# A change to a kernel

A Trainium2 kernel in Tile. Each change is traced through the code before it is run; then its result is given, and at the end why.

## The inputs

From the reference program:

~~~python
D_MODEL = 1024
BATCH = 1
SEQ = 256
DEPTH = 2
GRID_W = 64
CTX_LEN = 256
WIN_H = 8
WIN_W = 16
HD_A = 64
H_A = D_MODEL // 2 // HD_A
H_B = 4
DV_B = D_MODEL // 2 // H_B
DK_B = DV_B // 2
MLSTM_CHUNK = 64
HD_C = 128
H_C = D_MODEL // HD_C
KV_C = max(H_C // 4, 1)
Q_BLOCK = 128
ROPE_THETA = 10000.0
N_EXPERTS = 16
N_GROUPS = 4
EXP_PER_GROUP = N_EXPERTS // N_GROUPS
TOP_K = 2
D_FF_EXPERT = D_MODEL // 2
N_EVEN = (DEPTH + 1) // 2
N_ODD = DEPTH // 2
D_MIX = H_A * HD_A + H_B * DV_B
SIZES_EVEN = (H_A * HD_A, H_A * HD_A, H_A * HD_A,
              H_B * DK_B, H_B * DK_B, H_B * DV_B, H_B * DV_B, 4 * H_B)
D_IN_EVEN = sum(SIZES_EVEN)
SIZES_ODD = (H_C * HD_C, KV_C * HD_C, KV_C * HD_C)
D_IN_ODD = sum(SIZES_ODD)
EPS = 1e-6
NEG_BIG = -1e30
N_HEADS = 8
HEAD_DIM = 128
N_KV_HEADS = 2
ROPE_FRACTION_DIV = 4
ROPE_THETA_2 = 500000.0
IDX_HEADS = 8
IDX_DIM = 64
TOPK_MAX = 256
CONF_WIDTH = D_MODEL
CONF_KERNEL = 31
SC_WIDTH = D_MODEL
SC_KERNEL = 3
FFN_DIM = 2816
def setup_inputs(seed=0):
    out = dict(first_inputs(seed))
    for name, value in second_inputs(seed + 1).items():
        if name != "x":
            out[name + "_2"] = value
    return out
def setup_inputs(seed=0):
    import zlib
    import numpy as np
    out = dict(_drawn_inputs(seed))
    spreads = {}
    factors = {'na_q_norm_g': 8.0,
     'na_k_norm_g': 7.615,
     'na_rpb': 8.0,
     'gqa_q_norm_g': 5.25,
     'gqa_k_norm_g': 5.199,
     'q_norm_g_2': 5.98,
     'k_norm_g_2': 5.862,
     'conf_conv_b_2': 4.98,
     'conf_ln_b_2': 8.0,
     'ffn_conv_b_2': 4.958}
    for name, (base, spread) in spreads.items():
        noise = np.random.default_rng([zlib.crc32(name.encode()), seed]).standard_normal(out[name].shape)
        drawn = base * np.exp(spread * noise) if base else spread * noise
        out[name] = __import__('jax').numpy.asarray(drawn.astype(out[name].dtype))
    for name, factor in factors.items():
        out[name] = (out[name] * factor).astype(out[name].dtype)
    return out
~~~

## The kernel

This version passes the check below. Parts that the changes do not touch are left out, as marked.

~~~python
from contextlib import ExitStack
import numpy as np
import concourse.bass as bass
import concourse.tile as tile
from concourse import mybir
F32 = mybir.dt.float32
F32R = mybir.dt.float32r
BF = mybir.dt.bfloat16
I32 = mybir.dt.int32
AF = mybir.ActivationFunctionType
ALU = mybir.AluOpType
AX = mybir.AxisListType
PSUM = bass.MemoryType.PSUM
P = 128
D = 1024
KD = D // P
EPS = 1e-6
BIG = 1e30
PICKED = -3.0e38
class Core:
    def __init__(self, tc, ctx, ins):
        self.tc, self.nc, self.ins = tc, tc.nc, ins
        nc = self.nc
        pool = lambda name, bufs, **kw: ctx.enter_context(tc.tile_pool(name=name, bufs=bufs, **kw))
        self.between = None
        self.tmp_pool = lambda name: tc.tile_pool(name=name, bufs=1, reuse_waits="tile")
        self.const = pool("const", 1)
# ... lines 28 to 37 left out
        self.ident = c.tile([P, P], F32, name="ident")
        nc.sync.dma_start(self.ident, ins["c_ident"])
        self.identb = c.tile([P, P], BF, name="identb")
        nc.vector.tensor_copy(self.identb, self.ident)
        self.ones = c.tile([P, P], F32, name="ones")
        nc.gpsimd.memset(self.ones, 1.0)
        self.mhalf = c.tile([P, 64], F32, name="mhalf")
        nc.gpsimd.memset(self.mhalf, -0.5)
    def h_tiles(self, T):
        return tuple(self.hpool.tile([P, KD, T], F32R, name=n, tag=n) for n in ("hh", "hl"))
    def acc(self, name="acc"):
        return self.acc_p.tile([P, 512], F32, name=name, tag="acc")
    def ps(self, name="ps"):
        return self.ps_p.tile([P, 512], F32, name=name, tag="ps")
    def raw(self, more=None):
        self.turn = (self.turn + 1) % (self.RAW + (self.MORE if more else 0))
        if self.turn < self.RAW:
            return self.raw_p.tile([P, 2, 512], F32, name="raw", tag="raw")
        return more.tile([P, 2, 512], F32, name="rawm", tag="rawm", bufs=self.MORE)
    def load(self, src, n):
        raw = self.raw()
        self.nc.sync.dma_start(raw[:, :, :n], src.rearrange("(k p) n -> p k n", p=P))
        return raw
    def split_w(self, raw, n=512):
        nc = self.nc
        h = self.wh_p.tile([P, 2, 512], F32R, name="wh", tag="wh")
        l = self.wl_p.tile([P, 2, 512], F32R, name="wl", tag="wl")
        with self.tc.high_priority():
            nc.scalar.copy(h[:, :, :n], raw[:, :, :n])
            nc.vector.tensor_tensor(l[:, :, :n], raw[:, :, :n], h[:, :, :n], op=ALU.subtract)
        return h, l
    def chunks(self, w, n, raws=None):
        for k in range(0, w.shape[0] // P, 2):
            raw = raws.pop(0) if raws else self.load(w[k * P:(k + 2) * P, :], n)
            yield (k, *self.split_w(raw, n))
            if self.between:
                self.between()
    def mm3(self, out, a, b, start, stop):
        nc = self.nc
        nc.tensor.matmul(out, a[0], b[0], start=start, stop=False, skip_group_check=True)
        nc.tensor.matmul(out, a[0], b[1], start=False, stop=False, skip_group_check=True)
        nc.tensor.matmul(out, a[1], b[0], start=False, stop=stop, skip_group_check=True)
    def lin_tok(self, x, w, n, tiles, outs, raws=None):
        nk = w.shape[0] // P
        for k0, h, l in self.chunks(w, n, raws):
            for t, out in zip(tiles, outs):
                for k in range(2):
                    a = [v[:, k0 + k, t * P:(t + 1) * P] for v in x]
                    self.mm3(out, a, (h[:, k, :n], l[:, k, :n]), k0 + k == 0, k0 + k == nk - 1)
    def lin_feat(self, x, w, n, T, out, t0=0, raws=None):
        nk = w.shape[0] // P
        for k0, h, l in self.chunks(w, n, raws):
            for j in range(n // P):
                o, first = out(j)
                for k in range(2):
                    a = (h[:, k, j * P:(j + 1) * P], l[:, k, j * P:(j + 1) * P])
                    b = [v[:, k0 + k, t0:t0 + T] for v in x]
                    self.mm3(o, a, b, first and k0 + k == 0, k0 + k == nk - 1)
    def lin_feat2(self, x, w, n, raws=None):
        banks = [self.acc().rearrange("p (j t) -> p j t", j=2) for _ in range(n // 256)]
        self.lin_feat(x, w, n, 256, lambda j: (banks[j // 2][:, j % 2, :], j % 2 == 0), raws=raws)
        return banks
    def split(self, h, l, src, scale=None):
        nc = self.nc
        if scale is None:
            nc.scalar.copy(h, src)
            nc.vector.tensor_tensor(l, src, h, op=ALU.subtract)
        else:
            nc.scalar.activation(h, src, AF.Copy, scale=scale)
            nc.vector.scalar_tensor_tensor(l, src, scale, h, op0=ALU.mult, op1=ALU.subtract)
    def transpose(self, out, in_):
        n = in_.partition_size() if hasattr(in_, "partition_size") else in_.shape[0]
        self.nc.tensor.transpose(out, in_, self.ident[:n, :n])
    def rsqrt_small(self, out, ms, n):
        self.nc.gpsimd.tensor_tensor(out, ms, self.mhalf[:, :n], op=ALU.pow)
class Stats:
    def __init__(self, c):
        self.c = c
        self.tot = c.st_p.tile([P, 512], F32, name="tot", tag="st")
        self.fresh = True
        self.left = {}
    def add(self, i, x):
        c, nc = self.c, self.c.nc
        _, n, w = x.shape
        sq = c.const.tile([P, 512], F32, name="sq", tag="sq", bufs=3)
# ... lines 123 to 131 left out
    def rstd(self, i, n=1):
        c, nc = self.c, self.c.nc
        assert not any(self.left[i + j] for j in range(2 * n))
        r = c.const.tile([P, 4], F32, name="rstd", tag="rstd", bufs=2)
# ... lines 136 to 145 left out
NQ, NKV, NI = 1024, 256, 584
O_KV = NQ
O_I = NQ + 2 * NKV
O_A = O_I + NI
O_C = O_A + 2048
O_G = O_C + 3072
FF = 2816
NF = FF // P
TAPS = 31
def cols2():
    at, n = {}, 0
    for name, w in (("n1", 8), ("cw", 8 * TAPS), ("cb", 8), ("lg", 8), ("lb", 8), ("sw", 24), ("n2", 8),
                    ("fw", 3 * 2 * NF), ("fb", 2 * NF)):
        at[name] = (n, w)
        n += w
    return at, n
def block2_layer(c, L, x, w, st):
    nc, tc = c.nc, c.tc
    T = 256
    at, ncol = cols2()
    split = at["n2"][0]
    def tmp(shape=(P, 2, T), name="t2"):
        return s.tile(list(shape), F32, name=name, tag="t2", bufs=6)
    def tma(shape=(P, 2, T), name="ta"):
        return s.tile(list(shape), F32, name=name, tag="ta", bufs=7)
    def norm_split(gname, st):
        hh = s.tile([P, KD, T], F32R, name="hh")
        hl = s.tile([P, KD, T], F32R, name="hl")
        r = st.rstd(0)[0]
        for k in range(KD):
            t = s.tile([P, T], F32, name="nt", tag="nt", bufs=3)
            nc.vector.scalar_tensor_tensor(t, x[:, k, :], g(gname, k), r, op0=ALU.mult, op1=ALU.mult)
            c.split(hh[:, k, :], hl[:, k, :], t)
        return hh, hl
    with ExitStack() as ctx:
        s = ctx.enter_context(c.tmp_pool(name=f"b2_{L}"))
        col = s.tile([P, split], F32, name="col")
        nc.sync.dma_start(col, w["cols"][:, :split])
        g = lambda name, i: col[:, at[name][0] + i:at[name][0] + i + 1]
        gqk = s.tile([P, 2, P], F32, name="gqk")
        nc.sync.dma_start(gqk, w["qkg"])
        h = norm_split("n1", st)
        W = w["w_in"]
        cw2 = s.tile([P, 8 * TAPS], F32, name="cw2")
        nc.vector.tensor_scalar(cw2, col[:, at["cw"][0]:at["cw"][0] + 8 * TAPS], 0.5, None, op0=ALU.mult)
        conf = s.tile([P, 8, T], F32, name="conf")
        aps = []
        def conv_in(j):
# ... lines 194 to 200 left out
            for b in range(2):
                tg = tmp()
                nc.scalar.activation(tg, ga[b], AF.Tanh, scale=0.5)
                ap = s.tile([P, 2, T + TAPS - 1], F32, name="ap", tag="ap", bufs=4)
# ... lines 205 to 208 left out
        qk = s.tile([P, 2, 10, P], F32, name="qk")
        v = s.tile([P, 2, 256], F32, name="v")
        ix = s.tile([P, 2, NI], F32, name="ix")
        ms = s.tile([P, 2, 10], F32, name="ms")
        rs = s.tile([P, 2, 10], F32, name="rs")
        def qk_heads(ps, t, h0, n, gi):
            sq = tma((P, 4, P))
            pv = ps[:, :n * P].rearrange("p (h d) -> p h d", d=P)
            nc.scalar.activation(sq[:, :n, :], pv, AF.Square)
            m = ms[:, t, h0:h0 + n]
            nc.vector.tensor_reduce(m, sq[:, :n, :], axis=AX.X, op=ALU.add)
            nc.vector.tensor_scalar(m, m, 1.0 / P, EPS, op0=ALU.mult, op1=ALU.add)
            c.rsqrt_small(rs[:, t, h0:h0 + n], m, n)
            for i in range(n):
                nc.vector.scalar_tensor_tensor(qk[:, t, h0 + i, :], pv[:, i, :], rs[:, t, h0 + i:h0 + i + 1],
                                               gqk[:, gi, :], op0=ALU.mult, op1=ALU.mult)
# ... lines 225 to 239 left out
        for (xv, nh, half, off) in ((ix[:, :, :576].rearrange("p t (h d) -> p t h d", d=64), 9, 8, 64),
# ... lines 241 to 243 left out
            for t in range(2):
                ta, tb = tma((P, 10, 32)), tma((P, 10, 32))
                bc = lambda a: a.unsqueeze(1).to_broadcast((P, nh, a.shape[-1]))
                xr = xv[:, t, :nh, :2 * half]
                A, B = ta[:, :nh, :2 * half], tb[:, :nh, :2 * half]
# ... lines 249 to 252 left out
        iw = s.tile([P, 2, 8], F32, name="iw")
        nc.vector.tensor_scalar(iw, ix[:, :, 576:584], 8.0 ** -0.5 * 64.0 ** -0.5, None, op0=ALU.mult)
        iqT = s.tile([P, 4, T], F32, name="iqT")
        ikT = s.tile([P, T], F32, name="ikT")
# ... lines 257 to 267 left out
        maskb = s.tile([P, 2, T], BF, name="maskb")
        for t in range(2):
            n = (t + 1) * P
            sc = s.tile([P, T], F32, name="sc", tag="sc", bufs=1)
            for hd in range(8):
# ... lines 273 to 278 left out
                nc.vector.scalar_tensor_tensor(sc[:, :n], rel[:, :n], iw[:, t, hd:hd + 1],
                                               c.caus[:, t, :n] if hd == 0 else sc[:, :n],
                                               op0=ALU.mult, op1=ALU.add)
            top = s.tile([P, 8], F32, name="top", tag="top", bufs=2)
            for r in range(8):
                nc.vector.max(top, sc[:, :n])
                nc.vector.match_replace(sc[:, :n], top, sc[:, :n], PICKED)
            nc.vector.tensor_scalar(sc[:, :n], sc[:, :n], PICKED, BIG, op0=ALU.is_equal, op1=ALU.mult)
            nc.vector.scalar_tensor_tensor(maskb[:, t, :n], sc[:, :n], -BIG, c.caus[:, t, :n],
                                           op0=ALU.add, op1=ALU.add)
        qT = s.tile([P, 8, T], F32, name="qT")
        kT = s.tile([P, 2, T], F32, name="kT")
        for t in range(2):
            for j in range(3):
                ps = c.ps()
                n = 4 if j < 2 else 2
                for i in range(n):
                    c.transpose(ps[:, i * P:(i + 1) * P], qk[:, t, 4 * j + i, :])
                dst = qT[:, 4 * j:4 * j + 4, t * P:(t + 1) * P] if j < 2 else kT[:, :, t * P:(t + 1) * P]
                nc.scalar.copy(dst, ps[:, :n * P].rearrange("p (i q) -> p i q", q=P))
        scale = P ** -0.5
        for t in range(2):
            n = (t + 1) * P
            for hp in range(4):
# ... lines 303 to 308 left out
                mx = s.tile([P, 2], F32, name="mx", tag="mx", bufs=2)
                nc.vector.tensor_reduce(mx, ps[:, :, :n], axis=AX.X, op=ALU.max)
                nc.vector.tensor_scalar(mx, mx, -scale, None, op0=ALU.mult)
                sm = s.tile([P, 2], F32, name="sm", tag="sm", bufs=2)
# ... lines 313 to 332 left out
        sch = s.tile([P, 8, T], F32R, name="sch", tag="bh")
        scl = s.tile([P, 8, T], F32R, name="scl", tag="bl")
        for j in range(2):
# ... lines 336 to 343 left out
            for b in range(2):
                cx = s.tile([P, 2, T + 2], F32, name="cx", tag="cx", bufs=1)
# ... lines 346 to 357 left out
        mg = s.tile([P, 8, T], F32, name="mg")
        def gates(i):
            out = []
            for j in range(2):
                c0 = O_G + i * 1024 + j * 512
                ba = c.lin_feat2(h, W[:, c0:c0 + 512], 512)
                gt = s.tile([P, 4, T], F32, name="gt", tag="gt", bufs=2)
                for b in range(2):
                    nc.scalar.activation(gt[:, 2 * b:2 * b + 2, :], ba[b], AF.Tanh, scale=0.5)
                out.append(gt)
            return out
        def branch(gt, xs, wt, first):
            for j in range(2):
                ba = c.lin_feat2(xs, wt[:, j * 512:(j + 1) * 512], 512)
                for b in range(2):
                    k = 4 * j + 2 * b
                    gk = gt[j][:, 2 * b:2 * b + 2, :]
                    if first:
                        nc.vector.scalar_tensor_tensor(mg[:, k:k + 2, :], gk, 1.0, ba[b], op0=ALU.add, op1=ALU.mult)
                    else:
                        t_ = tmp()
                        nc.vector.scalar_tensor_tensor(t_, gk, 1.0, ba[b], op0=ALU.add, op1=ALU.mult)
                        nc.vector.tensor_tensor(mg[:, k:k + 2, :], mg[:, k:k + 2, :], t_, op=ALU.add)
        gt = gates(2)
        branch(gt, (sch, scl), w["w_sc_out"], True)
        oh = s.tile([P, 8, T], F32R, name="oh", tag="bh")
        ol = s.tile([P, 8, T], F32R, name="ol", tag="bl")
# ... lines 385 to 388 left out
        for k in range(8):
            y = conf[:, k, :]
            for tap in range(TAPS):
                wv = cw2[:, k * TAPS + tap:k * TAPS + tap + 1]
                src = aps[k // 2][:, k % 2, tap:tap + T]
                if tap == 0:
                    nc.scalar.activation(y, src, AF.Identity, bias=g("cb", k), scale=wv)
                else:
                    nc.vector.scalar_tensor_tensor(y, src, wv, y, op0=ALU.mult, op1=ALU.add)
        tot = c.ps("tot")
        for k in range(KD):
            nc.tensor.matmul(tot[:, :T], c.ones, conf[:, k, :], start=k == 0, stop=k == KD - 1)
        mu = s.tile([P, T], F32, name="mu", tag="nt", bufs=3)
# ... lines 402 to 408 left out
        ch = s.tile([P, 8, T], F32R, name="ch", tag="bh")
        cl = s.tile([P, 8, T], F32R, name="cl", tag="bl")
        for k in range(KD):
            t_ = s.tile([P, T], F32, name="nt", tag="nt", bufs=3)
# ... lines 413 to 418 left out
        mh = s.tile([P, 8, T], F32R, name="mh", tag="bh")
        ml = s.tile([P, 8, T], F32R, name="ml", tag="bl")
        for k in range(0, KD, 2):
            c.split(mh[:, k:k + 2, :], ml[:, k:k + 2, :], mg[:, k:k + 2, :], scale=0.5)
        st = Stats(c)
# ... lines 424 to 429 left out
    with ExitStack() as ctx:
        s = ctx.enter_context(c.tmp_pool(name=f"f2_{L}"))
        col = s.tile([P, ncol - split], F32, name="col")
        nc.sync.dma_start(col, w["cols"][:, split:])
        g = lambda name, i: col[:, at[name][0] - split + i:at[name][0] - split + i + 1]
        h = norm_split("n2", st)
        fh = s.tile([P, NF, T], F32R, name="fh")
        fl = s.tile([P, NF, T], F32R, name="fl")
        def conv(ps, dst, f0):
            u = s.tile([P, 2, T + 2], F32, name="u", tag="u", bufs=2)
            nc.gpsimd.memset(u[:, :, :2], 0.0)
            nc.scalar.copy(u[:, :, 2:], ps)
            for i in range(2):
                f = f0 + i
                nc.scalar.activation(dst[:, i, :], ps[:, i, :], AF.Identity, bias=g("fb", f), scale=g("fw", 3 * f + 2))
                for tap in (1, 0):
                    nc.vector.scalar_tensor_tensor(dst[:, i, :], u[:, i, tap:tap + T], g("fw", 3 * f + tap),
                                                   dst[:, i, :], op0=ALU.mult, op1=ALU.add)
        for j0 in range(0, NF, 4):
            n = min(4, NF - j0) * P
            c0 = j0 * P
            gs = []
            ba = c.lin_feat2(h, w["w_up"][:, c0:c0 + n], n)
            for b in range(n // 256):
                t_ = s.tile([P, 2, T], F32, name="ga", tag="ga", bufs=4)
# ... lines 455 to 457 left out
            for b in range(n // 256):
                va = s.tile([P, 2, T], F32, name="va", tag="va", bufs=2)
                conv(ba[b], va, NF + j0 + 2 * b)
                th = s.tile([P, 2, T], F32, name="fth", tag="fth", bufs=2)
# ... lines 462 to 464 left out
                c.split(fh[:, k:k + 2, :], fl[:, k:k + 2, :], th)
        st = Stats(c) if L == 0 else None
        for j in range(2):
            ba = c.lin_feat2((fh, fl), w["w_down"][:, j * 512:(j + 1) * 512], 512)
# ... lines 469 to 474 left out
def block2_consts(c, pool):
    nc = c.nc
    c.rope2 = pool.tile([P, 2, 96], F32, name="rope2")
    nc.sync.dma_start(c.rope2, c.ins["c_rope2"])
    c.caus = pool.tile([P, 2, 256], F32, name="caus")
    nc.sync.dma_start(c.caus, c.ins["c_caus"])
def to_feature_major(c, xt, x, st, i0):
    nc = c.nc
    for t in range(2):
        for j in range(2):
            ps = c.ps()
            for i in range(4):
                c.transpose(ps[:, i * P:(i + 1) * P], xt[:, t, (4 * j + i) * P:(4 * j + i + 1) * P])
            xv = x[:, 4 * j:4 * j + 4, t * P:(t + 1) * P]
            nc.vector.tensor_copy(xv, ps.rearrange("p (i q) -> p i q", q=P))
            st.add(i0 + t, xv)
def to_token_major(c, pool, x, t0, dst):
    nc = c.nc
    for t in range(2):
        xt = pool.tile([P, D], F32, name="xt", tag="xt", bufs=3)
        for j in range(2):
            ps = c.ps()
            for i in range(4):
                c.transpose(ps[:, i * P:(i + 1) * P], x[:, 4 * j + i, t0 + t * P:t0 + (t + 1) * P])
            nc.vector.tensor_copy(xt[:, 4 * j * P:(4 * j + 4) * P], ps)
        nc.sync.dma_start(dst[t * P:(t + 1) * P, :], xt)
E_IN = 3088
NEG_START = -3.0e38
def silu_cols(c):
    nc = c.nc
    cs = c.b1.tile([P, KD, 32], F32, name="cs")
    nc.gpsimd.memset(cs, 0.0)
    cv = c.b1.tile([P, KD, 2], F32, name="cv")
    nc.sync.dma_start(cv, c.ins["c_both"])
    th = c.b1.tile([P, KD, 2], F32, name="cth")
    nc.scalar.activation(th, cv, AF.Tanh, scale=0.5)
    nc.vector.tensor_scalar(th, th, 0.5, 0.5, op0=ALU.mult, op1=ALU.add)
    nc.vector.tensor_tensor(cs[:, :, :2], th, cv, op=ALU.mult)
    c.cs = cs
class Mods:
    def __init__(self, c, L):
        self.c, self.L = c, L
        self.m = c.b1.tile([P, 48, 2], F32, name=f"mod{L}")
        self.b = c.b1.tile([P, 48], F32, name=f"adab{L}")
        c.nc.sync.dma_start(self.b, c.ins[f"adab_{L}"])
    def part(self, sc, bank, slots=()):
        c, nc = self.c, self.c.nc
        w = c.ins["ada_w"][self.L]
        o = bank()
        for k in range(KD):
            src = w[k * P:(k + 1) * P, sc * 2048:(sc + 1) * 2048].rearrange("p (g n) -> p g n", g=4)
            raw = slots[k] if k in slots else [c.raw(), c.raw()]
            for a in range(2):
                nc.sync.dma_start(raw[a], src[:, 2 * a:2 * a + 2, :])
            for g in range(4):
                nc.tensor.matmul(o[32 * g:32 * g + 32, :], c.cs[:, k, :], raw[g // 2][:, g % 2, :], start=k == 0,
                                 stop=k == KD - 1, skip_group_check=True)
            if k < KD - 1:
                yield
        row = c.const.tile([P, 512], F32, name="adarow", tag="sq", bufs=3)
        nc.scalar.copy(row, o)
        pt = c.ps("adat")
        for j in range(4):
            c.transpose(pt[:, j * P:(j + 1) * P], row[:, j * P:(j + 1) * P])
        src = pt.rearrange("p (j g r) -> p g j r", g=4, r=32)[:, :, :, 0:2]
        dst = self.m[:, 16 * sc:16 * sc + 16, :].rearrange("p (g j) r -> p g j r", g=4)
        bias = self.b[:, 16 * sc:16 * sc + 16].rearrange("p (g j) -> p g j", g=4)
        for r in range(2):
            nc.vector.tensor_tensor(dst[:, :, :, r], src[:, :, :, r], bias, op=ALU.add)
        yield
    def col(self, i, k, r):
        return self.m[:, 8 * i + k, r:r + 1]
    def scale(self, name, i, gain):
        nc = self.c.nc
        a = self.c.b1.tile([P, KD, 2], F32, name=f"{name}{self.L}")
        for r in range(2):
            nc.vector.scalar_tensor_tensor(a[:, :, r], self.m[:, 8 * i:8 * i + 8, r], 1.0, gain,
                                           op0=ALU.add, op1=ALU.mult)
        return a
def modulate(c, s, segs, A, mods, shift, put):
    for k in range(KD):
        for i, (x, r, rstd) in enumerate(segs):
            t = s.tile([P, 256], F32, name="nt", tag="nt", bufs=3)
            c.nc.vector.scalar_tensor_tensor(t, x[:, k, :], A[:, k, r:r + 1], rstd, op0=ALU.mult, op1=ALU.mult)
            put(i, k, t, mods.col(shift, k, r))
def modulate_split(c, s, segs, A, mods, h):
    nc = c.nc
    def put(i, k, t, b):
        hv, lv = (v[:, k, 256 * i:256 * i + 256] for v in h)
        nc.scalar.activation(hv, t, AF.Identity, bias=b)
        nc.vector.scalar_tensor_tensor(lv, t, b, hv, op0=ALU.add, op1=ALU.subtract)
    modulate(c, s, segs, A, mods, 0, put)
def modulate_normed(c, s, segs, A, mods, h):
    nc = c.nc
    for k, (xn, r, t0) in ((k, seg) for k in range(KD) for seg in segs):
        hv, lv = (v[:, k, t0:t0 + 256] for v in h)
        a, b = A[:, k, r:r + 1], mods.col(0, k, r)
        nc.scalar.activation(hv, xn[:, k, :], AF.Identity, bias=b, scale=a)
        t = s.tile([P, 256], F32, name="nt", tag="nt", bufs=2)
        nc.vector.tensor_scalar(t, xn[:, k, :], a, b, op0=ALU.mult, op1=ALU.add)
        nc.vector.tensor_tensor(lv, t, hv, op=ALU.subtract)
def softmax_rows(c, s, pr, ps, n, scale):
    nc = c.nc
    mx = s.tile([P, 1], F32, name="mx", tag="mx", bufs=4)
    nc.vector.tensor_reduce(mx, ps[:, :n], axis=AX.X, op=ALU.max, negate=True)
    if scale != 1.0:
        nc.vector.tensor_scalar(mx, mx, scale, None, op0=ALU.mult)
    sm = s.tile([P, 1], F32, name="sm", tag="sm", bufs=4)
    nc.scalar.activation(pr[:, :n], ps[:, :n], AF.Exp, bias=mx, scale=scale, accum_out=sm)
    nc.vector.reciprocal(sm, sm)
    nc.vector.tensor_scalar(pr[:, :n], pr[:, :n], sm, None, op0=ALU.mult)
def even_mixer(c, s, h, xl, xc, mods, ada):
    nc, ins = c.nc, c.ins
    W = ins["even_w_in"]
    c.between = lambda: ada(1, 24)
    t4 = lambda shape, name="t4": s.tile(list(shape), F32, name=name, tag="t4", bufs=3)
    t2 = lambda shape, name="t2": s.tile(list(shape), F32, name=name, tag="t2", bufs=7)
    cst = s.tile([P, 4], F32, name="ecst")
    nc.sync.dma_start(cst, ins["e_cols"])
    gqs = s.tile([P, 1], F32, name="gqs")
    nc.vector.tensor_scalar(gqs, cst[:, 0:1], 0.125, None, op0=ALU.mult)
    tri = s.tile([P, 2, P], F32, name="tri")
    nc.sync.dma_start(tri, ins["c_tri"])
    rev = s.tile([P, P], F32, name="rev")
    nc.sync.dma_start(rev, ins["c_rev"])
    mqk = s.tile([P, 4, 512], F32, name="mqk", tag="mqk")
    banks = [c.acc() for _ in range(4)]
    c.lin_feat(h, W[:, 1536:2048], 512, 512, lambda j: (banks[j], True))
    for j in range(4):
        nc.scalar.activation(mqk[:, j, :], banks[j], AF.Copy, scale=0.125 if j < 2 else 1.0)
    wg = t4((P, KD, P))
    nc.sync.dma_start(wg, ins["e_wg"])
    wgh, wgl = (s.tile([P, KD, P], F32R, name=n, tag="t4", bufs=3) for n in ("wgh", "wgl"))
# ... lines 608 to 611 left out
    G = t2((P, 512))
# ... lines 613 to 626 left out
    R = 64
# ... lines 628 to 632 left out
    nc.scalar.activation(e1, e1, AF.Ln, bias=c.ones[:R, 0:1])
    nc.vector.scalar_tensor_tensor(fr, fr, 0.0, e1, op0=ALU.min, op1=ALU.subtract)
    F = t2((P, 512))[:R]
    nc.gpsimd.memset(e1, 1.0)
# ... lines 637 to 640 left out
    M = t2((P, 512))[:R]
    nc.vector.tensor_tensor_scan(M, u, u, NEG_START, op0=ALU.max, op1=ALU.max)
    nc.vector.tensor_scalar(nM, M, -1.0, None, op0=ALU.mult)
    nc.vector.tensor_tensor(F, F, M, op=ALU.add)
    nc.scalar.activation(em, F, AF.Exp, scale=-1.0)
    gq = s.tile([P, 4, 3, 8], F32, name="gq")
# ... lines 647 to 656 left out
    nMr = s.tile([8, 512], F32, name="nMr")
# ... lines 658 to 661 left out
    mv = s.tile([P, 4, 4, 129], F32, name="mv", tag="mv")
# ... lines 663 to 667 left out
    qaT = s.tile([P, 4, 512], F32, name="qaT", tag="qaT")
    kaT = s.tile([P, 4, 512], F32, name="kaT", tag="kaT")
    def put(dst, qn, gain):
        for t in range(4):
            ps = c.ps()
            for j in range(4):
                c.transpose(ps[:, j * P:(j + 1) * P], qn[t][:, 2 * j:2 * j + 2, :].rearrange("p a d -> p (a d)"))
            nc.scalar.activation(dst[:, :, t * P:(t + 1) * P], ps.rearrange("p (j q) -> p j q", q=P), AF.Copy, scale=gain)
    late = None
    for dst, c0, gain in ((qaT, 0, gqs), (kaT, 512, cst[:, 1:2])):
# ... lines 678 to 682 left out
        for t in range(4):
# ... lines 684 to 687 left out
            m = s.tile([P, 8], F32, name="ms", tag="ms", bufs=4)
# ... lines 689 to 694 left out
    va = s.tile([P, 4, 512], F32, name="va", tag="va")
# ... lines 696 to 700 left out
    hm = s.tile([P, 4, 4, P], F32, name="hm", tag="hm")
    for hd in range(4):
        ada(2, 24)
# ... lines 704 to 710 left out
        PT = {}
        for jt in range(4):
            i0 = 0 if jt < 2 else 256
            S = c.acc()
            nc.tensor.matmul(S[:, i0:], kT[:, jt * P:(jt + 1) * P], qT[:, i0:], start=True, stop=True)
            for d in range(2):
                if d == 0:
                    rest = [(jt * P + P, 512)] if jt < 3 else []
                else:
                    rest = {0: [(256, 512)], 1: [(0, P), (256, 512)], 2: [], 3: [(256, 384)]}[jt]
                E = t2((P, 512))
# ... lines 722 to 727 left out
                pt = s.tile([P, 512 - i0], F32, name="PT", tag=f"PT{i0}", bufs=4)
# ... lines 729 to 732 left out
        for it in range(4):
            num = c.acc()
            for d in range(2):
                js = need[d][it]
                for j in js:
                    p0 = it * P - (0 if j < 2 else 256)
                    nc.tensor.matmul(num[:, 129 * d:129 * d + 129], PT[d, j][:, p0:p0 + P], mv[:, j, hd, :],
                                     start=j == js[0], stop=j == js[-1])
            nv = num[:, :258].rearrange("p (d v) -> p d v", d=2)
            dn = s.tile([P, 2], F32, name="dn", tag="dn", bufs=4)
            nc.vector.scalar_tensor_tensor(dn, nv[:, :, 128], -1.0, gq[:, it, 2, hd:hd + 5:4], op0=ALU.mult,
                                           op1=ALU.max)
            nc.vector.tensor_tensor(dn, dn, nv[:, :, 128], op=ALU.max)
            nc.vector.reciprocal(dn, dn)
            hv = hm[:, it, hd, :]
            nc.vector.tensor_scalar(hv, nv[:, 0, 0:128], dn[:, 0:1], None, op0=ALU.mult)
            nc.vector.scalar_tensor_tensor(hv, nv[:, 1, 0:128], dn[:, 1:2], hv, op0=ALU.mult, op1=ALU.add)
    mo = s.tile([P, 4, 512], F32, name="mo", tag="mqk")
# ... lines 751 to 757 left out
    for t in range(4):
        sq = t2((P, 4, P))
        nc.scalar.activation(sq, hm[:, t], AF.Square)
        m = s.tile([P, 4], F32, name="ms", tag="ms", bufs=4)
        nc.vector.tensor_reduce(m, sq, axis=AX.X, op=ALU.add)
# ... lines 763 to 775 left out
    for hp in range(4):
        ada(1, 24)
        for seg in (1, 0):
            nk = 4 if seg else 2
            po = c.ps()
            for i in range(2):
# ... lines 782 to 805 left out
            c.split(cat[0][:, hp, t0:t0 + 256], cat[1][:, hp, t0:t0 + 256], po[:, :256])
    c.between = None
    ada(24, 24)
    st = Stats(c)
    for j in range(2):
        banks = [c.acc() for _ in range(4)]
        c.lin_feat(cat, ins["even_w_out"][:, j * 512:(j + 1) * 512], 512, 512, lambda i: (banks[i], True))
        for i in range(4):
            k = 4 * j + i
# ... lines 815 to 819 left out
NE, FE = 16, 512
def first_max(nc, s, v, iota, name):
    shp = list(v.shape)
    n = shp[2]
    mx = s.tile(shp[:2], F32, name=name + "x")
    nc.vector.tensor_reduce(mx, v, axis=AX.X, op=ALU.max)
    cand = s.tile(shp, F32, name=name)
    nc.vector.tensor_tensor(cand, v, mx.unsqueeze(2).to_broadcast(shp), op=ALU.is_equal)
    nc.vector.scalar_tensor_tensor(cand, cand, -100.0, iota[:, :n].unsqueeze(1).to_broadcast(shp), op0=ALU.mult,
                                   op1=ALU.add)
    mn = s.tile(shp[:2], F32, name=name + "m")
    nc.vector.tensor_reduce(mn, cand, axis=AX.X, op=ALU.min)
    return cand, mn
def rest_of_experts(c, s, L, segs, mods, hd, oh, wk, pk, overi, yd, nt):
    nc, tc, ins = c.nc, c.tc, c.ins
    T = nt * P
    w1, w3, w2 = (ins[n][L] for n in ("exp_w1", "exp_w3", "exp_w2"))
    rest_d = c.dram.tile([NE, T], F32, name=f"rest{L}")
    flag = nc.values_load(overi[0:1, 0:1], min_val=0, max_val=1)
    with tc.If(flag > 0):
        zero = s.tile([P, D], F32, name="zero", tag="xt", bufs=3)
# ... lines 841 to 843 left out
        rest = s.tile([P, nt, NE], F32, name="rest")
        part = s.tile([P, nt, NE], F32, name="restp")
        w = s.tile([P, 2, nt], F32, name="restw")
        nc.vector.tensor_scalar(w, pk, float(P), None, op0=ALU.is_ge)
        nc.vector.tensor_tensor(w, wk, w, op=ALU.mult)
        for k in range(2):
            nc.vector.tensor_tensor(part if k else rest, oh[:, k], w[:, k].unsqueeze(2).to_broadcast((P, nt, NE)),
                                    op=ALU.mult)
        nc.vector.tensor_tensor(rest, rest, part, op=ALU.add)
# ... lines 853 to 855 left out
        rr = s.tile([NE, T], F32, name="restr")
        nc.vector.tensor_copy(rr, ps[:NE, :T])
        nc.sync.dma_start(rest_d[:, :], rr)
        with tc.For_i(0, NE, 1) as e:
            wc = s.tile([P, nt], F32, name="restc")
            nc.sync.dma_start(wc, rest_d[bass.ds(e, 1), :].rearrange("o (t p) -> p (o t)", p=P))
            for t in range(nt):
                row = s.tile([P, D], F32, name="resth", tag="xt", bufs=3)
                nc.sync.dma_start(row, hd[t * P:(t + 1) * P, :])
                hT = s.tile([P, KD, P], F32, name="resthT", tag="xt", bufs=3)
# ... lines 866 to 871 left out
                for o, w in ((a, w1), (b, w3)):
                    for k in range(KD):
                        wt = s.tile([P, FE], F32, name="restm", tag="mtf", bufs=2)
                        nc.sync.dma_start(wt, w[bass.ds(e, 1), :, :].rearrange("o (p k) n -> k p (o n)", k=KD)[k])
                        nc.tensor.matmul(o, hT[:, k, :], wt, start=k == 0, stop=k == KD - 1)
                f = s.tile([P, FE], F32, name="restf", tag="xt", bufs=3)
# ... lines 878 to 883 left out
                fT = s.tile([P, 4, P], F32, name="restt", tag="xt", bufs=3)
# ... lines 885 to 887 left out
                for j in range(2):
                    o = c.acc()
                    for k in range(4):
                        wt = s.tile([P, FE], F32, name="restm", tag="mtf", bufs=2)
# ... lines 892 to 894 left out
                    y = s.tile([P, FE], F32, name="resty", tag="xt", bufs=3)
# ... lines 896 to 903 left out
def moe(c, s, L, segs, mods, A, st):
    nc, tc, ins = c.nc, c.tc, c.ins
    T = 256 * len(segs)
# ... lines 907 to 909 left out
    for i in range(3):
        xg = s.tile([P, D], F32, name=f"xg{i}")
        nc.gpsimd.memset(xg, 0.0)
        xgs.append(xg)
    rw = s.tile([P, KD, 32], F32, name="rw")
    nc.sync.dma_start(rw, ins["m_rw"])
    mc = s.tile([P, 3 * NE + 12 + 2 * P], F32, name="mc")
# ... lines 917 to 919 left out
    slot = mc[:, 2 * NE + 12:2 * NE + 12 + P]
    ub = s.tile([P, P], BF, name="ub")
    nc.vector.tensor_copy(ub, mc[:, 2 * NE + 12 + P:2 * NE + 12 + 2 * P])
    pick = mc[:, 2 * NE + 12 + 2 * P:]
    ob = s.tile([P, P], BF, name="ob")
    nc.gpsimd.memset(ob, 1.0)
    hh = [s.tile([P, 2, T], F32, name="hT", tag="rawm", bufs=c.MORE) for _ in range(4)]
    hT = lambda k, cols: hh[k // 2][:, k % 2, cols]
    part = c.acc()
    rstds = st.rstd(0, len(segs))
    def put(i, k, u, b):
        cols = slice(256 * i, 256 * i + 256)
        nc.scalar.activation(hT(k, cols), u, AF.Identity, bias=b)
        g = 32 * (k % 4)
        nc.tensor.matmul(part[g:g + 32, cols], rw[:, k, :], hT(k, cols), start=k < 4 and i == 0, stop=k >= 4,
                         skip_group_check=True)
    modulate(c, s, [(x, r, rstds[i]) for i, (x, r) in enumerate(segs)], A, mods, 3, put)
    sg = s.tile([P, T], F32, name="sg", tag="mtf", bufs=2)
# ... lines 938 to 942 left out
    small = lambda n, *w, dt=F32: s.tile([P, *w, nt, NE], dt, name=n)
    sc, sl = small("sc"), small("sl")
    nc.scalar.activation(sc, lg[:, :nt * NE].rearrange("p (t e) -> p t e", e=NE), AF.Tanh, scale=0.5)
    hd = c.dram.tile([T, D], F32, name=f"hd{L}")
    yd = c.dram.tile([2 * T, D], F32, name=f"yd{L}")
    for t in range(nt):
        xt = s.tile([P, D], F32, name="xt", tag="xt", bufs=3)
# ... lines 950 to 959 left out
    hi = s.tile([P, nt * 4, 2], F32, name="hi")
    nc.vector.tensor_tensor(hi, pr[:, :, :, 0], pr[:, :, :, 1], op=ALU.max)
    two = s.tile([P, nt * 4, 2], F32, name="two")
    nc.vector.tensor_tensor(two, pr[:, :, :, 0], pr[:, :, :, 1], op=ALU.add)
    gs, g2 = (s.tile([P, nt * 4], F32, name=n) for n in ("gs", "g2"))
    nc.vector.tensor_tensor(gs, hi[:, :, 0], hi[:, :, 1], op=ALU.add)
    nc.vector.tensor_tensor(g2, two[:, :, 0], two[:, :, 1], op=ALU.max)
    nc.vector.tensor_tensor(gs, gs, g2, op=ALU.max)
    cand, mn = first_max(nc, s, gs.rearrange("p (t g) -> p t g", g=4), iota, "fg")
    nc.vector.tensor_tensor(cand, cand, mn.unsqueeze(2).to_broadcast((P, nt, 4)), op=ALU.not_equal)
# ... lines 970 to 972 left out
    oh = small("oh", 2)
    flat = lambda a: a.rearrange("p t e -> p (t e)")
    for k in range(2):
        cand, mn = first_max(nc, s, sl, iota, f"fe{k}")
# ... lines 977 to 979 left out
    both = s.tile([P, nt, NE], BF, name="both")
    nc.vector.tensor_tensor(both, oh[:, 0], oh[:, 1], op=ALU.add)
    pp = c.ps()
    for t in range(nt + 1):
        for j in range(min(t + 1, nt)):
            nc.tensor.matmul(pp[:, t * NE:(t + 1) * NE], ub if j == t else ob, both[:, j, :], start=j == 0,
                             stop=j == min(t, nt - 1), skip_group_check=True)
    shp = (P, 2, nt, NE)
    rk = s.tile([P, 2, nt, 2, NE], F32R, name="rk")
# ... lines 989 to 993 left out
    pk = s.tile([P, 2, nt], F32, name="pk")
    nc.vector.tensor_reduce(pk, tp, axis=AX.X, op=ALU.add)
    po = c.ps()
    sbs = s.tile([P, 2 * nt, P], F32R, name="slotb", tag="xt", bufs=3)
# ... lines 998 to 1004 left out
    idx = s.tile([P, 2 * NE], I32, name="idx")
    none = s.tile([P, 2 * NE], F32, name="none")
    nc.vector.tensor_scalar(none, po[:, :2 * NE], 0.0, float(1 << 20), op0=ALU.is_equal, op1=ALU.mult)
    nc.vector.scalar_tensor_tensor(idx, po[:, :2 * NE], -1.0, none, op0=ALU.add, op1=ALU.add)
    over = s.tile([P, 2], F32, name="over")
    nc.vector.tensor_reduce(over[:, 0:1], pp[:, nt * NE:(nt + 1) * NE], axis=AX.X, op=ALU.max)
    nc.vector.tensor_scalar(over[:, 1:2], over[:, 0:1], float(P), None, op0=ALU.is_gt)
    overi = s.tile([1, 1], I32, name="overi")
# ... lines 1013 to 1015 left out
    wk = s.tile([P, 2, nt], F32, name="wk")
    nc.vector.tensor_reduce(wk, ws, axis=AX.X, op=ALU.add)
    den = s.tile([P, nt], F32, name="den")
# ... lines 1019 to 1029 left out
    wsl = s.tile([P, NE], F32, name="wsl")
    nc.vector.tensor_copy(wsl, pw[:, :NE])
    def part(w, k):
        raw = c.raw(s)
        v = raw if w.shape[-1] == 512 else raw.rearrange("p a n -> p (a n)").unsqueeze(1)
        nc.sync.dma_start(v, w.rearrange("(p k a) n -> k p a n", k=4, p=P)[k])
        return raw
    parts = lambda w: [lambda k=k: part(w, k) for k in range(4)]
    queue = []
    for e in range(NE + 1):
# ... lines 1040 to 1043 left out
    ready = [queue.pop(0)() for _ in range(c.RAW + c.MORE)]
    take = lambda: ready.pop(0) if ready else queue.pop(0)()
    rest_of_experts(c, s, L, segs, mods, hd, oh, wk, pk, overi, yd, nt)
    def gather(e):
        nc.gpsimd.indirect_dma_start(out=xgs[e % 3], out_offset=None, in_=hd[:, :],
                                     in_offset=bass.IndirectOffsetOnAxis(ap=idx[:, e:e + 1], axis=0),
                                     bounds_check=T - 1, oob_is_err=False)
    def tokens(e):
        xg = xgs[e % 3]
        xh = s.tile([P, KD, P], F32R, name="xh")
        xl = s.tile([P, KD, P], F32R, name="xl")
        for j in range(2):
            ps = c.ps()
            for i in range(4):
                c.transpose(ps[:, i * P:(i + 1) * P], xg[:, (4 * j + i) * P:(4 * j + i + 1) * P])
            c.split(xh[:, 4 * j:4 * j + 4, :], xl[:, 4 * j:4 * j + 4, :], ps.rearrange("p (i q) -> p i q", q=P))
        if e + 2 < NE:
            gather(e + 2)
        return xh, xl
    def up(e, x, last):
# ... lines 1064 to 1068 left out
        th = s.tile([P, FE], F32, name="mth")
        nc.scalar.activation(th, a, AF.Tanh, scale=0.5)
        nc.vector.scalar_tensor_tensor(th, th, 1.0, a, op0=ALU.add, op1=ALU.mult)
        f = s.tile([P, FE], F32, name="mtf", tag="mtf", bufs=2)
        q = lambda a: a.rearrange("t (p i) -> t p i", i=4)
        nc.vector.tensor_tensor(f.rearrange("t (i p) -> t p i", i=4), q(th), q(b), op=ALU.mult)
        return f, last
    def features(th):
        fh = s.tile([P, 4, P], F32R, name="fh")
        fl = s.tile([P, 4, P], F32R, name="fl")
        ps = c.ps()
        for i in range(4):
            c.transpose(ps[:, i * P:(i + 1) * P], th[:, i * P:(i + 1) * P])
        c.split(fh, fl, ps.rearrange("p (i q) -> p i q", q=P), scale=0.5)
        return fh, fl
    def down(e, fh, fl):
        y = s.tile([P, D], F32, name="ye", tag="xt", bufs=3)
        o = [c.acc(), c.acc()]
        for k in range(4):
            wh, wl = c.split_w(take())
            for j in range(2):
                c.mm3(o[j], (fh[:, k, :], fl[:, k, :]), (wh[:, j, :], wl[:, j, :]), k == 0, k == 3)
        for j in range(2):
            nc.scalar.activation(y[:, j * 512:(j + 1) * 512], o[j], AF.Copy, scale=wsl[:, e:e + 1])
        nc.gpsimd.indirect_dma_start(out=yd[:, :], out_offset=bass.IndirectOffsetOnAxis(
            ap=idx[:, NE + e:NE + e + 1], axis=0), in_=y, in_offset=None, bounds_check=2 * T - 1, oob_is_err=False)
# ... lines 1095 to 1104 left out
    st = Stats(c)
    rows = yd.rearrange("(t p k) d -> t p k d", p=P, k=2)
    def onto(t, j, ps):
        x, r = segs[t // 2]
        t0 = (t % 2) * P
        for i in range(4):
            k = 4 * j + i
            nc.vector.scalar_tensor_tensor(x[:, k, t0:t0 + P], ps[:, i * P:(i + 1) * P], mods.col(5, k, r),
                                           x[:, k, t0:t0 + P], op0=ALU.mult, op1=ALU.add)
        st.add(t, x[:, 4 * j:4 * j + 4, t0:t0 + P])
    todo = None
    for t in range(nt):
        g = []
        for k in range(2):
            g.append(s.tile([P, D], F32, name="yg", tag="rawm", bufs=c.MORE))
# ... lines 1120 to 1131 left out
def odd_mixer(c, s, h, xl, mods, ada):
    nc, ins = c.nc, c.ins
    W = ins["odd_w_in"]
    t2 = lambda shape, name="t2": s.tile(list(shape), F32, name=name, tag="t2", bufs=6)
    t4 = lambda shape, name="t4": s.tile(list(shape), F32, name=name, tag="t4", bufs=3)
    gqk = s.tile([P, 2, P], F32, name="ogqk")
    nc.sync.dma_start(gqk, ins["o_gqk"])
    rope = s.tile([P, 2, 256], F32, name="rope2d")
    nc.sync.dma_start(rope, ins["c_rope1"])
    qk = s.tile([P, 2, 8, P], F32, name="oq")
    kk = s.tile([P, 4, 2, P], F32, name="ok")
    v = s.tile([P, 4, 256], F32, name="ov")
    def heads(pv, n, gain, dst):
        sq = t2((P, 4, P))
        nc.scalar.activation(sq[:, :n, :], pv, AF.Square)
        m = s.tile([P, 4], F32, name="ms", tag="ms", bufs=4)
        nc.vector.tensor_reduce(m[:, :n], sq[:, :n, :], axis=AX.X, op=ALU.add)
        nc.vector.tensor_scalar(m[:, :n], m[:, :n], 1.0 / P, EPS, op0=ALU.mult, op1=ALU.add)
        c.rsqrt_small(m[:, :n], m[:, :n], n)
        for i in range(n):
            nc.vector.scalar_tensor_tensor(dst[:, i, :], pv[:, i, :], m[:, i:i + 1], gain, op0=ALU.mult, op1=ALU.mult)
    def rotate(x, t, n):
        A, B = t2((P, 4, P)), t2((P, 4, P))
        bc = lambda a: a.unsqueeze(1).to_broadcast((P, n, a.shape[-1]))
        nc.vector.tensor_tensor(A[:, :n], x, bc(rope[:, t, 0:P]), op=ALU.mult)
        nc.vector.tensor_tensor(B[:, :n, 0::2], x[:, :, 1::2], bc(rope[:, t, P:2 * P:2]), op=ALU.mult)
        nc.vector.tensor_tensor(B[:, :n, 1::2], x[:, :, 0::2], bc(rope[:, t, P + 1:2 * P:2]), op=ALU.mult)
        nc.vector.tensor_tensor(x, A[:, :n], B[:, :n], op=ALU.add)
    c.between = lambda: ada(1, 40)
    kT = s.tile([P, 2, 512], F32, name="okT")
# ... lines 1162 to 1172 left out
    qT = s.tile([P, 8, 256], F32, name="oqT")
# ... lines 1174 to 1184 left out
    cat = tuple(s.tile([P, KD, 256], F32R, name=n) for n in ("och", "ocl"))
    c.between = None
    for hd in range(8):
        ada(1, 40)
# ... lines 1189 to 1204 left out
    st = Stats(c)
# ... lines 1206 to 1213 left out
def rope_half(n, rot, theta):
    inv = np.power(np.float32(theta), -np.arange(0, rot, 2, dtype=np.float32) / np.float32(rot)).astype(np.float32)
    ang = np.arange(n, dtype=np.float32)[:, None] * inv[None, :]
    return np.cos(ang).astype(np.float32), np.sin(ang).astype(np.float32)
def tok(a):
    return np.ascontiguousarray(a.reshape(-1, P, a.shape[-1]).transpose(1, 0, 2))
def shape_constants():
    out = {"c_ident": np.eye(P, dtype=np.float32)}
    c1, s1 = rope_half(256, 32, 500000.0)
    c2, s2 = rope_half(256, 16, 500000.0)
    out["c_rope2"] = tok(np.concatenate([c1, c1, -s1, s1, c2, c2, -s2, s2], axis=1))
    q = np.arange(256)
    out["c_caus"] = tok(np.where(q[None, :] <= q[:, None], 0.0, -BIG).astype(np.float32))
    return out
def chan(a):
    a = np.asarray(a)
    C = a.shape[-1]
    a = a.reshape(-1, C // P, P)
    return np.ascontiguousarray(a.transpose(2, 1, 0)).reshape(P, -1)
def layout2(inp, L):
    v = lambda n: np.asarray(inp[n + "_2"])[L]
    cols = np.concatenate([chan(v("norm1_g")), chan(v("conf_conv_w")), chan(v("conf_conv_b")), chan(v("conf_ln_g")),
                           chan(v("conf_ln_b")), chan(v("sc_conv_w")), chan(v("norm2_g")), chan(v("ffn_conv_w")),
                           chan(v("ffn_conv_b"))], axis=1)
    qkg = np.broadcast_to(np.stack([v("q_norm_g"), v("k_norm_g")])[None], (P, 2, P))
    return {"cols": np.ascontiguousarray(cols), "qkg": np.ascontiguousarray(qkg)}
W2 = ("w_in", "w_attn_out", "w_conf_out", "w_sc_out", "w_o", "w_up", "w_down")
def layout1(inp):
    v = lambda n: np.asarray(inp[n])
    out = {}
    out["c_both"] = np.ascontiguousarray(np.stack([v("c")[0], v("c_ctx")]).reshape(2, KD, P).transpose(2, 1, 0))
# ... lines 1245 to 1254 left out
    out["e_wg"] = np.ascontiguousarray(wg.reshape(KD, P, P).transpose(1, 0, 2))
    two = lambda a: np.concatenate([a, a])
    out["e_cols"] = np.ascontiguousarray(np.stack([two(v("na_q_norm_g")[0]), two(v("na_k_norm_g")[0]), gb,
                                                   np.zeros(P, np.float32)], axis=1))
# ... lines 1259 to 1273 left out
    pick = np.tile(np.eye(32, NE, dtype=np.float32), (4, 1))
# ... lines 1275 to 1281 left out
def constants1():
    inv = np.power(np.float32(10000.0), -np.arange(32, dtype=np.float32) / np.float32(32)).astype(np.float32)
    tk = np.arange(256)
    ang = np.concatenate([(tk // 64).astype(np.float32)[:, None] * inv, (tk % 64).astype(np.float32)[:, None] * inv], axis=1)
    co, si = np.cos(ang).astype(np.float32), np.sin(ang).astype(np.float32)
    pairs = lambda a, b: np.stack([a, b], axis=2).reshape(256, P)
    rope = tok(np.concatenate([pairs(co, co), pairs(-si, si)], axis=1))
    i = np.arange(P)
    fwd = np.where(i[None, :] >= i[:, None], 0.0, -BIG)
    out = {"c_rope1": rope, "c_tri": np.ascontiguousarray(np.stack([fwd, fwd.T], axis=1).astype(np.float32)),
           "c_rev": np.ascontiguousarray(np.eye(P, dtype=np.float32)[::-1])}
    return out
BIG_W = ("x", "ctx", "ada_w", "even_w_in", "even_w_out", "odd_w_in", "odd_w_out", "exp_w1", "exp_w3", "exp_w2")
SINGLE = ("x", "ctx", "even_w_in", "even_w_out", "odd_w_in", "odd_w_out")
def program(tc, ins, out):
    nc = tc.nc
    with ExitStack() as ctx:
        c = Core(tc, ctx, ins)
        xl = c.act.tile([P, KD, 256], F32, name="xl")
        with ExitStack() as b1:
            c.b1 = b1.enter_context(c.tmp_pool(name="b1"))
            xc = c.b1.tile([P, KD, 256], F32, name="xc")
            with c.tmp_pool(name="even") as s:
                xt = []
                for n, tag in (("ctx", "hm"), ("x", "va")):
                    xt.append(s.tile([P, 2, D], F32, name="xt", tag=tag))
# ... lines 1308 to 1310 left out
                for L in range(2):
                    g = c.b1.tile([P, 16], F32, name=f"gains{L}")
# ... lines 1313 to 1320 left out
                for i, n in enumerate(("qaT", "kaT", "hm", "va")):
                    place = s.tile([P, 4, 512], F32, name="adaw", tag=n)
# ... lines 1323 to 1327 left out
                for i, x in enumerate((xc, xl)):
                    r = st.rstd(2 * i)[0]
                    xn.append(s.tile([P, KD, 256], F32, name=f"xn{i}", tag=("mqk", "mv")[i]))
# ... lines 1331 to 1334 left out
                A = mods[0].scale("A", 1, gains[0][:, 0:8])
                h = c.h_tiles(512)
                modulate_normed(c, s, ((xn[0], 1, 0), (xn[1], 0, 256)), A, mods[0], h)
                bank = lambda: c.st_p.tile([P, 512], F32, name="ada", tag="st")
                later = (None for m, i in ((0, 1), (0, 2), (1, 0), (1, 1), (1, 2)) for _ in mods[m].part(i, bank))
                done = [0]
                def ada(n, upto):
                    n = min(n, upto - done[0])
                    done[0] += n
                    for _ in range(n):
                        next(later)
                st = even_mixer(c, s, h, xl, xc, mods[0], ada)
            A = mods[0].scale("B", 4, gains[0][:, 8:16])
            with c.tmp_pool(name="moe0") as s:
                st = moe(c, s, 0, [(xc, 1), (xl, 0)], mods[0], A, st)
            A = mods[1].scale("A", 1, gains[1][:, 0:8])
            with c.tmp_pool(name="odd") as s:
# ... lines 1352 to 1354 left out
                modulate_split(c, s, ((xc, 1, rstds[0]), (xl, 0, rstds[1])), A, mods[1], h)
                st = odd_mixer(c, s, h, xl, mods[1], ada)
            A = mods[1].scale("B", 4, gains[1][:, 8:16])
            with c.tmp_pool(name="moe1") as s:
# ... lines 1359 to 1366 left out
def host_arrays(inputs):
    arrays = {}
    for n in BIG_W:
        a = np.asarray(inputs[n])
        arrays[n] = a[0] if n in SINGLE else a
    for n in W2:
        arrays[n] = np.asarray(inputs[n + "_2"])
# ... lines 1374 to 1380 left out
def kernel(**inputs):
    import concourse.bacc as bacc
    from concourse.bass_utils import run_bass_kernel_spmd
    nc = bacc.Bacc("TRN2", target_bir_lowering=False, num_devices=1)
    arrays = host_arrays(inputs)
    ins = {n: nc.dram_tensor(f"in_{n}", a.shape, mybir.dt.from_np(a.dtype), kind="ExternalInput").ap()
           for n, a in arrays.items()}
    out = nc.dram_tensor("out", (256, D), F32, kind="ExternalOutput").ap()
    with tile.TileContext(nc) as tc:
        program(tc, ins, out)
    r = run_bass_kernel_spmd(nc, [{f"in_{n}": a for n, a in arrays.items()}], core_ids=[0])
    return np.asarray(r.results[0]["out"]).reshape(1, 256, D)
~~~

## The check

Each version is built for the chip and then run in the instruction-level simulator with its race detector on. The run must end, and the outputs must be finite and agree with the reference within bounds. A version can fail by a data race, a semaphore race, a deadlock, NaN or inf, wrong values, a read of memory that it has not written, or a refusal by the build. The simulator fills memory that was never written with NaN and refuses most reads of bytes that still belong to an earlier tile. Tile gives a tile its slot at its first write; tiles of one tag take their slots in the order in which the code first writes them, while other ready work may be reordered; a deadlock over slots is found when the kernel is built. The race detector takes semaphore waits and drains, with what follows from them, as order. Queue order serves between TensorE's matmuls and transposes, except in the row-tile case below; on another engine it does not order a compute instruction's write after an earlier compute instruction's read, whatever the distance. It also counts as data races, when nothing orders them, two engines on one PSUM bank and 32-partition quadrant, reads included; two matmuls from different row tiles of one tiling mode into one bank and quadrant; and two Pool instructions in which different Q7 cores both read or both write the same 16 partitions, the cores being counted from each operand's start partition. A wait on an engine's compute instruction covers its earlier compute instructions. Most reads of SBUF or PSUM bytes last written under another tensor's name are refused, padding included.

## Change 1, to the kernel above

~~~diff
--- before.py
+++ after.py
@@ -586,7 +586,7 @@
 def even_mixer(c, s, h, xl, xc, mods, ada):
     nc, ins = c.nc, c.ins
     W = ins["even_w_in"]
-    c.between = lambda: ada(1, 24)
+    c.between = lambda: ada(1)
     t4 = lambda shape, name="t4": s.tile(list(shape), F32, name=name, tag="t4", bufs=3)
     t2 = lambda shape, name="t2": s.tile(list(shape), F32, name=name, tag="t2", bufs=7)
     cst = s.tile([P, 4], F32, name="ecst")
@@ -700,7 +700,7 @@
         nc.scalar.copy(va[:, t, :], banks[t])
     hm = s.tile([P, 4, 4, P], F32, name="hm", tag="hm")
     for hd in range(4):
-        ada(2, 24)
+        ada(2)
         r0 = 64 * (hd % 2)
         qT, kT = mqk[r0:r0 + 64, hd // 2, :], mqk[r0:r0 + 64, 2 + hd // 2, :]
         nb = []
@@ -774,7 +774,7 @@
         c.split(cat[0][:, 4:8, t * P:(t + 1) * P], cat[1][:, 4:8, t * P:(t + 1) * P],
                 ps.rearrange("p (j q) -> p j q", q=P), scale=0.5)
     for hp in range(4):
-        ada(1, 24)
+        ada(1)
         for seg in (1, 0):
             nk = 4 if seg else 2
             po = c.ps()
@@ -805,7 +805,7 @@
             t0 = 256 * seg
             c.split(cat[0][:, hp, t0:t0 + 256], cat[1][:, hp, t0:t0 + 256], po[:, :256])
     c.between = None
-    ada(24, 24)
+    ada(upto=24)
     st = Stats(c)
     for j in range(2):
         banks = [c.acc() for _ in range(4)]
@@ -1157,7 +1157,7 @@
         nc.vector.tensor_tensor(B[:, :n, 0::2], x[:, :, 1::2], bc(rope[:, t, P:2 * P:2]), op=ALU.mult)
         nc.vector.tensor_tensor(B[:, :n, 1::2], x[:, :, 0::2], bc(rope[:, t, P + 1:2 * P:2]), op=ALU.mult)
         nc.vector.tensor_tensor(x, A[:, :n], B[:, :n], op=ALU.add)
-    c.between = lambda: ada(1, 40)
+    c.between = lambda: ada(1)
     kT = s.tile([P, 2, 512], F32, name="okT")
     banks = [c.acc() for _ in range(4)]
     c.lin_tok(h, W[:, 1024:1536], 512, range(4), banks)
@@ -1185,7 +1185,7 @@
     cat = tuple(s.tile([P, KD, 256], F32R, name=n) for n in ("och", "ocl"))
     c.between = None
     for hd in range(8):
-        ada(1, 40)
+        ada(2)
         g0 = hd // 4
         pT = t4((P, 4, 2, P), "pT")
         for tq in range(2):
@@ -1202,6 +1202,7 @@
             nc.tensor.matmul(po[:, :256], v[:, b, g0 * P:(g0 + 1) * P], pT[:, b].rearrange("p t q -> p (t q)"),
                              start=b == 0, stop=b == 3)
         c.split(cat[0][:, hd, :], cat[1][:, hd, :], po[:, :256])
+    ada(upto=40)
     st = Stats(c)
     for j in range(2):
         banks = c.lin_feat2(cat, ins["odd_w_out"][:, j * 512:(j + 1) * 512], 512)
@@ -1338,8 +1339,8 @@
                 bank = lambda: c.st_p.tile([P, 512], F32, name="ada", tag="st")
                 later = (None for m, i in ((0, 1), (0, 2), (1, 0), (1, 1), (1, 2)) for _ in mods[m].part(i, bank))
                 done = [0]
-                def ada(n, upto):
-                    n = min(n, upto - done[0])
+                def ada(n=0, upto=0):
+                    n = min(n, 40 - done[0]) if n else max(upto - done[0], -done[0] % KD)
                     done[0] += n
                     for _ in range(n):
                         next(later)
~~~

### Trace

1. The hunks in order.
- `c.between = lambda: ada(1)` in `even_mixer`: the cap of 24 goes. It touches how many steps of `later` run there, with raws (tag "raw"), the "st" bank, tag "sq" and `c.ps`.
- `ada(2)` at the top of the `hd` loop: cap removed.
- `ada(1)` at the top of the `hp` loop: cap removed.
- `ada(upto=24)` after `c.between = None`: a flush replaces `ada(24, 24)`.
- `odd_mixer`: `c.between = lambda: ada(1)`.
- `odd_mixer`: `ada(2)` per head instead of one.
- `odd_mixer`: new `ada(upto=40)` before `Stats(c)`.
- `program`: `def ada(n=0, upto=0)` with `n = min(n, 40 - done[0]) if n else max(upto - done[0], -done[0] % KD)`.

2. Length of `later`. `part` yields after k = 0..6 and once more after the write of `self.m`: 8 yields. Five parts give 40. Step 8p+1 calls `o = bank()` and issues the first matmul with `start=k == 0`; step 8p+8 issues k = 7, copies the bank, transposes and adds the bias. `StopIteration` would need a 41st `next`. With n nonzero, `min(n, 40 - done[0])` caps at 40. With n zero, `upto` is at most 40 and `-done % 8` reaches at most the next multiple of 8, which is 40 for done up to 40. So `next(later)` never runs past the end.

3. Precedence of the new expression: `-done[0] % KD` is `(-done) % 8`. For done = 36 it gives 4; for done = 32 or 40, 0; for done = 20, 4, but then `24 - 20 = 4` as well. For done = 28 it is max(-4, 4) = 4, so 32. Each flush therefore ends at a multiple of 8 no smaller than `upto`. The name `KD` is the module constant 8, and this happens to be the yields per part.

4. Count in `even_mixer`. One lin call on 1024 rows has four chunks (k = 0, 2, 4, 6), each followed by `self.between()`. The mqk call is printed: done = 4. The lin calls for mv, q, k, va and mo are among omitted lines; if each is one call, done is 8, 12, 16, 20 before the `hd` loop. Then hd = 0: 22; hd = 1: 24; hd = 2: 26; hd = 3: 28. The passing code stops at 24, so steps 25 to 28 are new there. The mo call gives 32, the `hp` loop 33..36, and `ada(upto=24)` takes 4 more: 40. If mo did not go through `chunks`, the total would be 32 after `hp` and the flush would add 0. Either end is a multiple of 8.

5. Could an open ada bank meet `Stats(c)` on tag "st"? Both `bank` and `Stats.tot` draw from `c.st_p`, whose bufs are in an omitted line. If it were one slot, an unfinished part would hold it while the tot of `Stats` needs it, and that part's last step, later in code, would take its row on tag "sq" (bufs=3) behind the sq tiles of `Stats`, which wait for that tot: a cycle. In `even_mixer` the flush stands directly before `st = Stats(c)`, and step 3 shows it ends on a part boundary, so the last reader `nc.scalar.copy(row, o)` has been written out. The bank is released by that copy. In `odd_mixer` the new `ada(upto=40)` before `st = Stats(c)` does the same. The `moe0` Stats is created between them, at done = 40 or 32, again with no part open.

6. Is the earlier Stats still live when new steps write the "st" bank? The program's first `st` is read by `st.rstd(2 * i)` before `later` is created, so its last reader precedes every ada tile in code order. The extra parts (1,1) and (1,2) only follow part (1,0) on the same tag, as (1,0) follows (0,2).

7. Are the values ready where they are read? `mods[0]` parts 1 and 2 are the first 16 steps, part (1,0) the next 8, so after a flush to at least 24 the reads `mods[0].scale("B", 4, ...)`, `mods[1].scale("A", 1, ...)` (columns 8..15) and the shift columns 0..7 have writers ahead. Gate columns 16..23 and columns 32..47 of `mods[1]` come from parts (1,1) and (1,2): done by step 40, in the even mixer or before the odd Stats through `ada(upto=40)`. The odd mixer's gate lines are omitted, but the flush stands ahead of the code after the heads.

8. `odd_mixer` with done = 40: `ada(1)` gives min(1, 0) = 0, `ada(2)` 0, `ada(upto=40)` max(0, 0) = 0. No step runs. With done = 32, eight steps would remain, and the eight `ada(2)` calls alone would cover them.

9. Earlier writes of `mods[1].m`: it is a `c.b1` tile with its own name, so the slot lasts to the end of `b1`, across "even", "moe0" and "odd". `self.b` is loaded by DMA in `Mods.__init__`, before any part. Both are read under their own names. Each part writes `16 * sc:16 * sc + 16`, disjoint columns.

10. Raw slots. Each new step in the even mixer takes `[c.raw(), c.raw()]`, writes both by DMA and reads them in four matmuls at once, before any later raw in the code. A raw's release thus depends only on earlier code. Whether the omitted mo lines preload raws across the `hd` loop is not visible; the passing code already takes eight raws at hd = 0 and 1 there.

11. `self.turn` shifts phase: up to 32 extra raws in even, as many fewer in odd. Does `moe` rely on the phase? `ready` takes `c.RAW + c.MORE` consecutive turns modulo that same sum, so from any start it visits each "raw" slot and each "rawm" slot once. The hT tiles on "rawm" precede them in code, and taken tiles are consumed in queue order. The phase is immaterial.

12. New PSUM and engine pressure. A finishing step takes `c.ps("adat")`, inside a chunk callback or at the flush; its readers are the two bias adds issued immediately, so the slot frees without later code. The four matmuls of a step use K = 128, full rows, at columns 32g: different quadrants, no row tiles. The Trainium skill's PSUM page makes `first_mm` clear only the bank and the quadrants written, so four groups at start partitions 0, 32, 64 and 96 do not clear one another. No other tile lies in that bank while the part is open. ScalarE copies it only after the last matmul, through a tracked dependency, so no two engines meet on it.

13. Weighing. The change moves up to 16 steps from the odd mixer into the even one, with values unchanged. The riskiest new access is the "st" bank taken for parts (1,1) and (1,2) inside `even_mixer`; `ada(upto=24)` with `-done[0] % KD` closes it before `Stats(c)`. What remains open is only the raw rotation against unseen lines. The forecast is that the version passes.

Verdict before the run: it passes the check (chance of passing: 88 in 100).

### Result

The version passed the check.

## Why change 1 passed

A near version deadlocked:

~~~text
DeadlockException: Deadlock detected!
Tile sq_2977 (needed by I-2978, InstActivation from kernel.py::124) is waiting for a slot of tag 'sq' (without tag= or offset=, a tile's tag is its name) of pool 'const' (bufs=3); all of that tag's slots are held by sq_2962, sq_2967, sq_2972.
Tile tot_2836 (needed by I-2964, InstMatmult from kernel.py::128) is waiting for a slot of tag 'st' of pool 'st' (bufs=1); all of that tag's slots are held by ada_2235.
Tile wh_4109 (needed by I-4111, InstTensorCopy from kernel.py::66) is waiting for a slot of tag 'wh' (without tag= or offset=, a tile's tag is its name) of pool 'wh' (bufs=3); all of that tag's slots are held by wh_4079, wh_4089, wh_4099.
[cut]
~~~

From that version to this one:

~~~diff
--- before.py
+++ after.py
@@ -587,5 +587,5 @@
     nc, ins = c.nc, c.ins
     W = ins["even_w_in"]
-    c.between = lambda: ada(1, 40)
+    c.between = lambda: ada(1)
     t4 = lambda shape, name="t4": s.tile(list(shape), F32, name=name, tag="t4", bufs=3)
     t2 = lambda shape, name="t2": s.tile(list(shape), F32, name=name, tag="t2", bufs=7)
@@ -701,5 +701,5 @@
     hm = s.tile([P, 4, 4, P], F32, name="hm", tag="hm")
     for hd in range(4):
-        ada(2, 40)
+        ada(2)
         r0 = 64 * (hd % 2)
         qT, kT = mqk[r0:r0 + 64, hd // 2, :], mqk[r0:r0 + 64, 2 + hd // 2, :]
@@ -775,5 +775,5 @@
                 ps.rearrange("p (j q) -> p j q", q=P), scale=0.5)
     for hp in range(4):
-        ada(1, 40)
+        ada(1)
         for seg in (1, 0):
             nk = 4 if seg else 2
@@ -806,5 +806,5 @@
             c.split(cat[0][:, hp, t0:t0 + 256], cat[1][:, hp, t0:t0 + 256], po[:, :256])
     c.between = None
-    ada(40, 32)
+    ada(upto=24)
     st = Stats(c)
     for j in range(2):
@@ -1158,5 +1158,5 @@
         nc.vector.tensor_tensor(B[:, :n, 1::2], x[:, :, 0::2], bc(rope[:, t, P + 1:2 * P:2]), op=ALU.mult)
         nc.vector.tensor_tensor(x, A[:, :n], B[:, :n], op=ALU.add)
-    c.between = lambda: ada(1, 40)
+    c.between = lambda: ada(1)
     kT = s.tile([P, 2, 512], F32, name="okT")
     banks = [c.acc() for _ in range(4)]
@@ -1186,5 +1186,5 @@
     c.between = None
     for hd in range(8):
-        ada(1, 40)
+        ada(2)
         g0 = hd // 4
         pT = t4((P, 4, 2, P), "pT")
@@ -1203,4 +1203,5 @@
                              start=b == 0, stop=b == 3)
         c.split(cat[0][:, hd, :], cat[1][:, hd, :], po[:, :256])
+    ada(upto=40)
     st = Stats(c)
     for j in range(2):
@@ -1339,6 +1340,6 @@
                 later = (None for m, i in ((0, 1), (0, 2), (1, 0), (1, 1), (1, 2)) for _ in mods[m].part(i, bank))
                 done = [0]
-                def ada(n, upto):
-                    n = max(0, min(n, upto - done[0]))
+                def ada(n=0, upto=0):
+                    n = min(n, 40 - done[0]) if n else max(upto - done[0], -done[0] % KD)
                     done[0] += n
                     for _ in range(n):
~~~

The easiest place to break was the single bank that `bank` in `program` shares with `Stats`. Both take tag "st" of `c.st_p`, whose line is left out; the near version's message gives it as `bufs=1`. A part opened by `o = bank()` frees that bank only after its eighth step, when `nc.scalar.copy(row, o)` has read it.

The printed counts, with one lin call per omitted block, give 20 before the `hd` loop, 28 after it, 32 after mo and 36 after the `hp` loop. Both versions pace alike up to there.

The near version then ran `ada(40, 32)` with `max(0, min(n, upto - done[0]))`: at 36 that is 0, and part (1,2) stayed open. `tot_2836` waited for the slot held by `ada_2235`, while the steps that would free it came later in the code. The message names the tiles; that the `Stats` is the one in `even_mixer` is likely. The "wh" wait is a likely consequence; the "sq" wait is the link that step 5 describes, since the open part's row comes behind the sq tiles of `Stats`.

Here `ada(upto=24)` gives `max(24 - 36, -36 % 8)` = 4, so the part closes at 40 before `st = Stats(c)`. The deciding rule, from the message and the code, is slot order on a one-slot tag whose holder's last reader itself comes, by the order of another tag (here "sq", step 5), behind tiles that wait for that slot.

On a chip. No chip run of this version is shown, and a pass in the simulator leaves that open.

The trace in hindsight. The forecast was right. Steps 3 to 5 decided it: the flush always ends on a part boundary, and an open part would form a cycle with `Stats` if "st" had one slot.

Step 12 is false in "inside a chunk callback or at the flush": by step 4's own count, step 24 finishes in the `ada(2)` call at hd = 1, directly in the head loop. The slot argument survives, since the readers still follow at once.

Steps 4, 5 and 10 rested on left-out lines. The message settles `bufs=1` for step 5, and its held bank speaks for 36 rather than step 4's alternative of 32. The pass settles step 10's doubt about raws for the build and simulator only.

To carry over. When steps of an interleaved generator are re-paced, count where the generator stands at each later user of a one-slot tag it shares, and check that the flush ends on a boundary where its tile is released, even when the count has already passed the flush's target.
